# A change to a kernel

A Trainium2 kernel in raw Bass. Each change is traced through the code before it is run; then its result is given, and at the end why.

## The inputs

From the reference program:

~~~python
D_MODEL = 1024
BATCH = 1
SEQ = 512
DEPTH = 1
DEC_BATCH = 8
DEC_SEQ = 1
PAST_LEN = 2048
PAGE_SIZE = 128
H_A = 4
DK_A = 128
DV_A = 128
W_QK_A = H_A * DK_A
W_V_A = H_A * DV_A
C_CONV = 2 * W_QK_A + W_V_A
CONV_W = 4
CHUNK = 64
H_B = 8
HD_B = 64
W_B = H_B * HD_B
MOBA_BLOCK = 256
MOBA_TOPK = 3
Q_BLOCK = 64
ROPE_THETA = 500000.0
ROT_DIM = HD_B // 4
D_FF = 4 * D_MODEL
EPS = 1e-6
SPLIT_SIZES = (C_CONV, W_V_A, H_A, H_A, W_B, W_B, W_B, D_MODEL, D_MODEL)
N_IN = C_CONV + W_V_A + 2 * H_A + 3 * W_B + 2 * D_MODEL
F32 = jnp.float32
kernel_name = 'hybrid_gated_delta_moba_step'
_drawn_inputs = setup_inputs
def setup_inputs(seed: int = 0) -> dict:
    key = jax.random.key(seed)
    keys = jax.random.split(key, 20)
    n_pages = PAST_LEN // PAGE_SIZE
    n_pool = (DEC_BATCH * n_pages * 5) // 4
    def normal(k, shape, scale):
        return jax.random.normal(k, shape, F32) * scale
    def gain(k, shape):
        return 1.0 + normal(k, shape, 0.02)
    perm = jax.random.permutation(keys[4], n_pool)
    page_table = perm[:DEC_BATCH * n_pages].reshape(DEC_BATCH, n_pages).astype(jnp.int32)
    dt = jnp.exp(jax.random.uniform(keys[9], (DEPTH, H_A), F32, math.log(1e-3), math.log(1e-1)))
    return {
        'x_prompt': normal(keys[0], (BATCH, SEQ, D_MODEL), 1.0),
        'x_sample': normal(keys[1], (DEC_BATCH, DEC_SEQ, D_MODEL), 1.0),
        'cache_k': normal(keys[2], (DEPTH, n_pool, PAGE_SIZE, H_B, HD_B), 1.0),
        'cache_v': normal(keys[3], (DEPTH, n_pool, PAGE_SIZE, H_B, HD_B), 1.0),
        'page_table': page_table,
        'state_delta': normal(keys[5], (DEPTH, DEC_BATCH, H_A, DK_A, DV_A), 0.05),
        'state_conv': normal(keys[6], (DEPTH, DEC_BATCH, CONV_W - 1, C_CONV), 1.0),
        'norm1_w': gain(keys[7], (DEPTH, D_MODEL)),
        'w_in': normal(keys[8], (DEPTH, D_MODEL, N_IN), D_MODEL ** -0.5),
        'conv_w': normal(keys[10], (DEPTH, CONV_W, C_CONV), CONV_W ** -0.5),
        'a_log': jnp.log(jax.random.uniform(keys[11], (DEPTH, H_A), F32, 1.0, 16.0)),
        'dt_bias': dt + jnp.log(-jnp.expm1(-dt)),
        'delta_norm_w': gain(keys[12], (DEPTH, DV_A)),
        'w_proj_a': normal(keys[13], (DEPTH, W_V_A, D_MODEL), W_V_A ** -0.5),
        'w_proj_b': normal(keys[14], (DEPTH, W_B, D_MODEL), W_B ** -0.5),
        'w_out': normal(keys[15], (DEPTH, D_MODEL, D_MODEL), D_MODEL ** -0.5),
        'norm2_w': gain(keys[16], (DEPTH, D_MODEL)),
        'w_up': normal(keys[17], (DEPTH, D_MODEL, D_FF), D_MODEL ** -0.5),
        'w_down': normal(keys[18], (DEPTH, D_FF, D_MODEL), D_FF ** -0.5),
        'norm_f_w': gain(keys[19], (D_MODEL,)),
    }
def setup_inputs(seed=0):
    import zlib
    import numpy as np
    out = dict(_drawn_inputs(seed))
    spreads = {}
    factors = {'delta_norm_w': 65.478,
     'norm2_w': 9.353,
     'norm_f_w': 23.397,
     'cache_k': 4.447,
     'cache_v': 4.073}
    for name, (base, spread) in spreads.items():
        noise = np.random.default_rng([zlib.crc32(name.encode()), seed]).standard_normal(out[name].shape)
        drawn = base * np.exp(spread * noise) if base else spread * noise
        out[name] = jnp.asarray(drawn.astype(out[name].dtype))
    for name, factor in factors.items():
        out[name] = (out[name] * factor).astype(out[name].dtype)
    return out
~~~

## The kernel

This version passes the check below. Parts that the changes do not touch are left out, as marked.

~~~python
from contextlib import ExitStack
import numpy as np
import concourse.bass as bass
from concourse import mybir
ALU = mybir.AluOpType
ACT = mybir.ActivationFunctionType
AX = mybir.AxisListType
F32 = mybir.dt.float32
F32R = mybir.dt.float32r
I32 = mybir.dt.int32
U8 = mybir.dt.uint8
P = 128
DM = 1024
SEQ = 512
NS = 8
NT = SEQ + NS
KT = DM // P
PAST = 2048
PAGE = 128
NPAGE = PAST // PAGE
# ... lines 21 to 23 left out
HB, DB = 8, 64
# ... lines 25 to 30 left out
EPS = 1e-6
BIG = 1e30
CHUNK = 128
NCH = SEQ // CHUNK
# ... lines 35 to 49 left out
K_ID, K_ONE, K_TRI, K_CAUS, K_STRICT, K_INCT, K_LT8, K_ROPE = 0, 128, 256, 384, 512, 640, 768, 832
K_N = K_ROPE + 5 * ROT
# ... lines 52 to 59 left out
def delta_order():
    slots = [[(stage, c) for c in range(p, NCH, 2) for stage in STAGES] for p in range(2)]
# ... lines 62 to 65 left out
            order.append(slots[0][i])
        if i >= LAG:
            order.append(slots[1][i - LAG])
    return order
# ... lines 70 to 76 stand in the diff
    c[:, K_ID:K_ID + P] = np.eye(P)
    c[:, K_ONE:K_ONE + P] = 1.0
    c[:, K_TRI:K_TRI + P] = i[:, None] <= i[None, :]
    c[:, K_CAUS:K_CAUS + P] = np.where(i[None, :] <= i[:, None], 0.0, -BIG)
# ... lines 81 to 96 left out
class Link:
    def __init__(self, eng, sem):
        self.eng, self.sem, self.n = eng, sem, 0
    def __call__(self, ins):
        self.n = self.n + 1
        ins.then_inc(self.sem, 1)
        self.eng.wait_ge(self.sem, self.n)
def hybrid_step(nc, const_f, const_m, x_prompt, x_sample, cache_k, cache_v, page_table, state_delta, state_conv,
# ... lines 105 to 111 left out
    with ExitStack() as ctx:
        pos = [16512]
        def at(name, shape, dt=F32, offset=None):
            size = int(np.prod(shape[1:])) * (1 if dt == U8 else 4)
            if offset is None:
                offset = pos[0]
                pos[0] += (size + 31) // 32 * 32
            return nc.alloc_sbuf_tensor_at(name, shape, dt, offset=offset)
        w_raw = at("w_raw", [P, 4, KT, P])
        v_high = at("v_high", [P, 2, 2 * WB], F32R, pos[0] - 16384)
        v_low = at("v_low", [P, 2, 2 * WB], F32R, pos[0] - 8192)
        split_at = pos[0]
        w_high = at("w_high", [P, 2, KT, P], F32R)
        w_low = at("w_low", [P, 2, KT, P], F32R)
        sq_ = at("sqb", [P, 2, HA, DA], F32, split_at)
        wz = at("wz", [P, 2048 + 128], F32R, split_at + 4096)
# ... lines 128 to 133 stand in the diff
        probt = at("probt", [P, 2, 512], F32, ht_at + 6 * NT * 4)
        cf = at("cf", [P, K_N])
        cm = at("cm", [P, 2, LEVELS, P], U8)
        fw = at("fw", [P, R_N])
# ... lines 138 to 140 left out
        ss = at("ss", [P, 8])
        rstd = at("rstd", [P, 8])
# ... lines 143 to 147 left out
        gc = at("gc", [P, NCH, HA])
# ... lines 149 to 164 left out
        s4 = at("s4", [P, 64])
        s5 = at("s5", [P, 32])
        s6 = at("s6", [P, 32])
# ... lines 168 to 173 stand in the diff
        onb_h = at("onb_h", [P, 4, NT], F32R)
        onb_l = at("onb_l", [P, 4, NT], F32R)
        qb = at("qb", [P, NS, WB], F32, r2)
# ... lines 177 to 184 left out
        junk = at("junk", [P, DM], F32, r2 + 16640)
        xn = at("xn", [P, 2, NT], F32, r2 + 16640 + 4096)
        r1 = pos[0]
# ... lines 188 to 196 left out
        wr = at("wr", [R_N, P], F32, r1 + 28672 + 20480)
# ... lines 198 to 217 left out
        sq4 = at("sq4", [P, NCH, 2 * HA, DA], F32, d0)
        gate_b = at("gate_b", [P, 8, NT], F32, r1)
        mh = at("mh", [P, KT, NT], F32R, r1)
        ml = at("ml", [P, KT, NT], F32R, r1 + 16640)
        sga = at("sga", [P, NT], F32, r1 + 53248)
        sgb = at("sgb", [P, NT], F32, r1 + 55328)
        mx_ = at("mx_", [P, NT], F32, r1 + 57408)
        sqh = at("sqh", [P, 2, NT], F32, r1 + 33280)
# ... lines 226 to 233 stand in the diff
            return ps[0:rows, b * 512:b * 512 + n]
        def unit_ps(b):
            return ps[:, b * 1024 + 256:b * 1024 + 256 + NT]
        ident, ones = cf[:, K_ID:K_ID + P], cf[:, K_ONE:K_ONE + P]
        def sem(name):
            return ctx.enter_context(nc.semaphore(name))
# ... lines 240 to 248 stand in the diff
        a_own, v_own, g_own = sem("a_own"), sem("v_own"), sem("g_own")
        w_split_hi, w_split_lo, unit_done = sem("w_split_hi"), sem("w_split_lo"), sem("unit_done")
        unit_out = sem("unit_out")
        names = """x_squares ms_ready xt_turned ht_out xn_ready xh_out xl_out mq_turned mt_out mts_out vn_out qb_sums qb_out rope_k
            k_prod k_red conv_out silu_out tm_turned tm_out qk_turned qk_out att_sums att_max att_exp pt_turned
            pt_out att_pv onb_h_out onb_l_out sel_turned pv_done sq_out sq_red gu_ready gb_sums
            dec_in dec_n dec_t gl_in gl_out q_scaled qg_scaled k_scaled k_ready q_turned qt_out qg_turned
            qgt_out ktr_turned kt_out kk_sums an_ready qk_sums qkt_ready d_ready e_turned e_out lv_q0 lv_q1 lv_q_out0 lv_q_out1
# ... lines 257 to 263 stand in the diff
                lg_biased row_sums den_out gc_out ssr_in wz_low row_head sm_conv sm_ms sm_bd sm_decay sm_dlt sm_bdo
                sm_oms sm_on os_ready os_l inv_ready""".split(),
            "scalar": """root_ready rb_out sig_out sp_out tail_out lg_exp own_exp egc_out ssr_out wz_high wz_end sm_silu sm_root sm_bdin
                sm_t1o sm_osq sm_oroot sm_oh os_h""".split(),
            "tensor": """fw_turned rb_sums scr_turned ba_turned tail_turned sel2_turned bias_sums den_sums gc_sums sm_sums
                sm_bsums sm_kv sm_o sm_osum ss_sums""".split(),
        }
        once_sem = {engine: sem(f"{engine}_steps") for engine in once}
        once_at = {name: (engine, i) for engine, steps in once.items() for i, name in enumerate(steps)}
# ... lines 273 to 302 left out
        def split_high(act, u, base=0):
# ... lines 304 to 307 left out
            act.activation(w_high[:, u % 2], w_raw[:, s], ACT.Copy).then_inc(S_hi, 1)
# ... lines 309 to 312 left out
        def product(pe, u, out, rhs_h, rhs_l, ks=range(KT), before_k=None, first=0, whole=None):
# ... lines 314 to 327 left out
        def gate_share(n):
            return (GATES_EARLY - 1) * KT * (n + 1) // NA
        def low_done(i):
            return S["v_low_dve" if i % 2 else "v_low_pool"], i // 2 + 1
        block = ctx.enter_context(nc.Block())
        @block.sync
        def _(sp):
            sp.dma_start(cf[:], const_f).then_inc(id_landed, 16)
            for t in range(4):
                sp.dma_start(xin[:, t, :], xp[t * P:(t + 1) * P, :]).then_inc(x_landed[t], 16)
            sp.dma_start(xin[0:NS, 4, :], xs).then_inc(x_landed[4], 16)
            sp.dma_start(wr[R_N1:R_N1 + 8, :], norm1_w[0].rearrange("(t p) -> t p", p=P)).then_inc(c_landed, 16)
# ... lines 340 to 345 stand in the diff
            sp.dma_start(scr[:], state_conv[0].rearrange("b i c -> (b i) c")).then_inc(c_landed, 16)
            sp.dma_start(pt[:], page_table.rearrange("b n -> (b n)").rearrange("(o n) -> o n", o=1)).then_inc(pt_landed, 16)
            sp.dma_start(sc_sample[0, :, 0:2, :], state_conv[0, :, 1:3, :]).then_inc(stored, 16)
            sp.wait_ge(pt_landed, 16)
            npool = cache_k.shape[1]
            def stream(cache, first, base, b=None):
                for r in range(8):
# ... lines 353 to 355 left out
                    elif r >= 4 or not first:
# ... lines 357 to 376 left out
            for u in range(U_GATE + 12, U_MLP):
                load_unit(sp, u)
                if u == U_GATE + 12:
                    sp.wait_ge(S["s_out"], NCH)
                    sp.dma_start(sd_prompt[0, 0].rearrange("h d e -> d h e"), st[:, NCH % 2]).then_inc(stored, 16)
                if u == U_MERGE + 4:
                    sp.wait_ge(S["sm_outer_out"], 8)
                    sp.dma_start(sd_sample[0].rearrange("b h d e -> d (b h) e"), state[:]).then_inc(stored, 16)
                if u >= U_OUT:
                    j = u - U_OUT
                    sp.wait_ge(S["mix_ready"], j + 1)
                    sp.dma_start(ht[:, j], ht_dram[:, j]).then_inc(ht_landed, 16)
            with sp.Fori(0, 4) as g:
                for i in range(16):
                    sp.wait_ge(S_lo, g * 16 + (U_MLP + i - 3))
                    for half in range(2):
                        if i < 8:
                            src = w_up[0][512 * half:512 * half + 512, bass.ds(g * 1024 + i * P, P)]
                        else:
# ... lines 396 to 411 stand in the diff
        @block.gpsimd
        def _(g):
            g.wait_ge(S["qb_out"], NS)
            for b in range(NS):
                for r in range(8):
                    g.wait_ge(kv_landed[r % 4], b * 64 + 32 * (r // 4 + 1))
                    g.tensor_tensor(ring[:, r % 4], ring[:, r % 4], bc(qb[:, b:b + 1, :], [P, 2, WB]), ALU.mult)\
# ... lines 419 to 421 left out
            def wide(ap):
                return bc(ap.rearrange("p (h o) -> p h o", o=1), [P, HA, DA])
            values_done = [0]
            def values(n):
                for i in range(values_done[0], min(values_done[0] + n, GROUPS)):
                    if i % 2 == 0:
                        g.wait_ge(S["v_high_out"], i + 1)
                        g.tensor_tensor(v_low[:, i % 2], ring[:, i % 4].rearrange("p g c -> p (g c)"),
                                        v_high[:, i % 2].bitcast(F32), ALU.subtract).then_inc(S["v_low_pool"], 1)
                values_done[0] += n
            values(1)
            for stage, c in delta_order():
                values(VALUES.get(stage.rstrip("0123456789"), 0))
                if stage == "turn":
# ... lines 436 to 439 left out
                    g.tensor_tensor(vv, vv, wide(beta[:, c]), ALU.mult).then_inc(S["v_scaled"], 1)
# ... lines 441 to 443 left out
                    g.wait_ge(S["gl_out"], c + 1)
                    g.tensor_tensor(q, k, wide(glx[:, c, HA:]), ALU.mult).then_inc(g_own, 1)
                    g.wait_ge(g_own, c + 1)
# ... lines 447 to 452 stand in the diff
            link = Link(act, a_own)
            for t in range(5):
                n = P if t < 4 else NS
# ... lines 456 to 458 left out
                A(junk[0:n, :], xin[0:n, t, :], ACT.Square, accum_out=ss[0:n, t:t + 1]).then_inc(S["x_squares"], 1)
# ... lines 460 to 463 left out
            A(rstd[:], ss[:], ACT.Sqrt).then_inc(*did("root_ready"))
            act.wait_ge(*done("rb_sums"))
            A(rb[:], unit_ps(3), ACT.Copy).then_inc(*did("rb_out"))
            for k in range(KT):
                act.wait_ge(S["xn_ready"], k + 1)
                A(xh[:, k], xn[:, k % 2], ACT.Copy).then_inc(S["xh_out"], 1)
# ... lines 470 to 472 left out
            act.wait_ge(S["ht_out"], KT)
            act.dma_start(ht_dram, ht[:]).then_inc(ht_kept, 16)
            def turned_out(m):
# ... lines 476 to 480 left out
                A(dst, src, ACT.Copy).then_inc(S["mt_out"], 1)
# ... lines 482 to 490 left out
            for u, (kind, j, _) in enumerate(UNITS1):
# ... lines 492 to 495 left out
                if kind in "qkv":
# ... lines 497 to 499 left out
                    A(mq[:, m % 2], unit_ps(u % 2), ACT.Copy).then_inc(unit_out, 1)
                    if kind == "v":
                        act.wait_ge(unit_out, u + 1)
                        A(vnew_s[:, j], mq[:, m % 2, SEQ:NT], ACT.Copy).then_inc(S["vn_out"], 1)
                        act.wait_ge(S["vn_out"], j + 1)
                elif kind == "ba":
                    A(baf[:], unit_ps(u % 2)[0:8, :], ACT.Copy).then_inc(unit_out, 1)
                elif kind == "c":
# ... lines 508 to 513 left out
                    A(tail[:, j], unit_ps(u % 2)[:, SEQ - 3:NT], ACT.Copy).then_inc(unit_out, 1)
# ... lines 515 to 525 left out
                if u in (5, 6):
                    for b in range(4 * (u - 5), 4 * (u - 5) + 4):
                        act.wait_ge(S["qb_sums"], b + 1)
                        A(qb[:, b], bank(4 + b % 4), ACT.Copy).then_inc(S["qb_out"], 1)
                if u - 1 in m_of:
                    turned_out(m_of[u - 1])
                if u == 11:
                    act.wait_ge(S["rope_k"], 2)
                    act.dma_start(k_prompt[0, 0].rearrange("(t p) h d -> p t (h d)", p=P), mtqk[:, :, WB:])\
                        .then_inc(stored_kv, 16)
                    act.dma_start(k_sample[0].rearrange("b s h d -> (b s) (h d)"), mts[:, WB:2 * WB])\
                        .then_inc(stored_kv, 16)
                if u == 14:
# ... lines 539 to 542 left out
                    A(gt[:], gt[:], ACT.Ln, bias=1.0).then_inc(*did("sp_out"))
                if u == 15:
                    act.wait_ge(S["mt_out"], 12)
                    act.wait_ge(S["mts_out"], 12)
                    act.dma_start(v_prompt[0, 0].rearrange("(t p) h d -> p t (h d)", p=P), mtv[:])\
                        .then_inc(stored_kv, 16)
                    act.dma_start(v_sample[0].rearrange("b s h d -> (b s) (h d)"), mts[:, 2 * WB:])\
                        .then_inc(stored_kv, 16)
            def gate(n):
# ... lines 552 to 557 left out
                if n == 0:
                    act.wait_ge(ht_kept, 16)
                A((gate_a if n < 8 else gate_b)[:, n % 8], gate_ps(n), ACT.Sigmoid).then_inc(S["gate_out"], 1)
            act.wait_ge(stored_kv, 64)
# ... lines 562 to 571 left out
            def turned_probs(n):
# ... lines 573 to 576 left out
                A(probt[:, n % 2, 0:M], bank(2 + n % 2, M), ACT.Copy).then_inc(S["pt_out"], 1)
            def attention_high(c):
                act.wait_ge(S["att_pv"], HB * (c + 1))
                A(onb_h[:, :, c * P:(c + 1) * P], bank(4).rearrange("p (t c) -> p t c", t=4),
                  ACT.Copy).then_inc(S["onb_h_out"], 1)
            for n in range(NA):
# ... lines 583 to 587 left out
                A(prob[:, n % 2, 0:N], score_bank(n, N), ACT.Exp, bias=nbias[:, n % 3:n % 3 + 1],
                  accum_out=rs[:, n:n + 1]).then_inc(S["att_exp"], 1)
# ... lines 590 to 602 left out
            A(cst[:], ps[0:3 + NS, 5 * 512:5 * 512 + CC], ACT.Copy).then_inc(*did("tail_out"))
            act.wait_ge(*done("tail_out"))
            act.dma_start(sc_prompt[0, 0], cst[0:3, :]).then_inc(stored_cs, 16)
            act.dma_start(sc_sample[0, :, 2, :], cst[3:3 + NS, :]).then_inc(stored_cs, 16)
# ... lines 607 to 609 left out
            A(lg[:], lg[:], ACT.Exp, scale=ATT_SCALE).then_inc(*did("lg_exp"))
            A(own[:], own[:], ACT.Exp, scale=ATT_SCALE).then_inc(*did("own_exp"))
# ... lines 612 to 614 left out
            for c in range(NCH):
                A(sq4[:, c].rearrange("p a d -> p (a d)"), tm[:, c, 0:2 * HA * DA], ACT.Square).then_inc(S["sq_out"], 1)
# ... lines 617 to 619 left out
            A(qks[:], qks[:], ACT.Sqrt).then_inc(*did("ssr_out"))
            A(wz[:, 0:2048].rearrange("p (b g a h) -> p b g a h", b=NS, g=NPAGE, a=2)[:, :, :, 0],
              lg[:].rearrange("p b h g -> p b g h"), ACT.Copy).then_inc(*did("wz_high"))
            A(wz[:, 2048:], cf[:, K_ONE:K_ONE + P], ACT.Copy).then_inc(*did("wz_end"))
# ... lines 624 to 626 left out
            def values(n):
                for i in range(values_done[0], min(values_done[0] + n, GROUPS)):
# ... lines 629 to 631 left out
                    A(v_high[:, i % 2], ring[:, i % 4].rearrange("p g c -> p (g c)"), ACT.Copy)\
                        .then_inc(S["v_high_out"], 1)
# ... lines 634 to 640 left out
            for stage, c in delta_order():
# ... lines 642 to 656 left out
                elif stage == "turn":
                    act.wait_ge(S["q_turned"], c + 1)
                    A(Dm[:, p], by_head(bank(4 + 2 * p)), ACT.Copy).then_inc(S["qt_out"], 1)
                    act.wait_ge(S["ktr_turned"], c + 1)
                    A(Em[:, p], by_head(bank(5 + 2 * p)), ACT.Copy).then_inc(S["kt_out"], 1)
                    act.wait_ge(S["qg_turned"], c + 1)
                    A(qgt[:, p], by_head(bank(p)), ACT.Copy).then_inc(S["qgt_out"], 1)
                elif stage == "start":
                    act.wait_ge(S["e_turned"], c + 1)
                    A(Em[:, p], by_head(bank(4 + 2 * p)), ACT.Copy).then_inc(S["e_out"], 1)
                elif stage.startswith("left"):
                    act.wait_ge(S[f"lv_q{p}"], n_lv)
                    A(sq_[:, p], by_head(bank(p)), ACT.Copy).then_inc(S[f"lv_q_out{p}"], 1)
                elif stage == "inverse_k":
                    act.wait_ge(S["wt_sums"], c + 1)
                    A(Dm[:, p], by_head(bank(p)), ACT.Copy).then_inc(S["wt_out"], 1)
                elif stage == "new_v":
# ... lines 674 to 676 left out
                    A(vnew[:], by_head(bank(4 + 2 * p)), ACT.Copy).then_inc(S["vn_new"], 1)
                elif stage == "new_state":
                    act.wait_ge(S["o_sums"], c + 1)
                    A(sq_[:, p], by_head(bank(5 + 2 * p)), ACT.Square).then_inc(S["osq_out"], 1)
                elif stage == "normalise":
                    act.wait_ge(S["on_ms"], c + 1)
                    A(on_st[:, p], on_st[:, p], ACT.Sqrt).then_inc(S["on_root"], 1)
                elif stage == "keep_out":
                    act.wait_ge(S["on_gated"], c + 1)
                    if c == 0:
                        act.wait_ge(stored_cs, 32)
                    A(ona_h[:, :, c * P:(c + 1) * P], An[:, p], ACT.Copy).then_inc(S["ona_h_out"], 1)
# ... lines 689 to 691 left out
            act.wait_ge(S["ona_l_out"], NCH)
            act.dma_start(state[:], state_delta[0].rearrange("b h d e -> d (b h) e")).then_inc(st_landed, 16)
            act.wait_ge(S["on_turned"], NCH)
            act.wait_ge(S["vb_turned"], NS)
# ... lines 696 to 699 left out
            A(s1[:], cvs[:, 0:8, :].rearrange("p t b -> p (t b)"), ACT.Square).then_inc(*did("sm_silu"))
            gate(8)
            act.wait_ge(*done("sm_ms"))
            A(s1[:], s1[:], ACT.Sqrt).then_inc(*did("sm_root"))
# ... lines 704 to 708 left out
            A(knt[:], bank(5, DA, 32), ACT.Copy).then_inc(*did("sm_t1o"))
# ... lines 710 to 712 left out
            A(s1[:, 0:32], bank(4, 32), ACT.Square).then_inc(*did("sm_osq"))
            gate(14)
            act.wait_ge(*done("sm_oms"))
            A(s2[:, 0:32], s2[:, 0:32], ACT.Sqrt).then_inc(*did("sm_oroot"))
            act.wait_ge(*done("sm_on"))
            A(ona_h[:, :, SEQ:NT], s3[:, 0:32].rearrange("p (h b) -> p h b", h=HA), ACT.Copy).then_inc(*did("sm_oh"))
            act.wait_ge(*done("os_ready"))
            A(onb_h[:, :, SEQ:NT], s4[:, 0:32].rearrange("p (c b) -> p c b", c=4), ACT.Copy).then_inc(*did("os_h"))
            gate(15)
            for j in range(8):
                split_high(act, U_MERGE + j + 2)
                act.wait_ge(S["mix_ready"], j + 1)
                A(mh[:, j], mx_[:], ACT.Copy).then_inc(S["mh_out"], 1)
            for j in range(8):
                split_high(act, U_OUT + j + 2)
                act.wait_ge(S["h_out"], j + 1)
                if j >= 2:
                    act.wait_ge(S["ssum_ready"], j - 1)
                A(sqh[:, j % 2], ht[:, j], ACT.Square).then_inc(S["sq2_out"], 1)
                A(xh[:, j], ht[:, j], ACT.Copy, scale=fw[:, R_N2 + j:R_N2 + j + 1]).then_inc(S["hx_h"], 1)
            def mlp(g, last=False):
                for i in range(16):
                    if 1 <= i <= 8:
                        act.wait_ge(S["uu_ready"], g * 8 + i)
                        A(mh[:, i - 1], uu[:, (i - 1) % 2], ACT.Copy).then_inc(S["uh_out"], 1)
                    if not (last and i >= 14):
                        split_high(act, U_MLP + i + 2, g * 16)
                    if i < 8:
                        act.wait_ge(unit_done, g * 16 + (U_MLP + i + 1))
# ... lines 742 to 757 stand in the diff
            TT, TS, STT = v.tensor_tensor, v.tensor_scalar, v.scalar_tensor_tensor
            link(v.memset(ba[:], 0.0))
            v.memset(ss[:], 1.0).then_inc(S["ms_ready"], 1)
            for k in range(KT):
                v.wait_ge(S["xt_turned"], k + 1)
                v.tensor_copy(ht[:, k], unit_ps(k % 3)).then_inc(S["ht_out"], 1)
            v.wait_ge(S["ms_ready"], 1)
            v.wait_ge(S["x_squares"], 5)
            TS(ss[:], ss[:], 1.0 / DM, EPS, ALU.mult, ALU.add).then_inc(S["ms_ready"], 1)
            v.wait_ge(*done("root_ready"))
            v.reciprocal(rstd[:], rstd[:]).then_inc(*did("rstd_ready"))
            v.wait_ge(*done("fw_turned"))
            v.tensor_copy(fw[:], ps[:, 1024:1024 + R_N]).then_inc(*did("fw_out"))
            v.wait_ge(*done("fw_out"))
            v.wait_ge(*done("rb_out"))
            for k in range(KT + 1):
                if k < KT:
# ... lines 775 to 778 left out
                    STT(xn[:, k % 2], ht[:, k], fw[:, R_N1 + k:R_N1 + k + 1], rb[:], ALU.mult, ALU.mult)\
# ... lines 780 to 787 left out
            for i in range(3):
                ins = v.tensor_copy(xp4[:, :, :, i],
                                    bank(6, 12 * 24).rearrange("p (t b i) -> p t b i", t=12, i=3)[:, :, :, i])
                if i == 2:
# ... lines 792 to 798 stand in the diff
            def reduce_keys(n0, n):
                for i in range(n0, n0 + n):
                    b, r = divmod(i, 8)
                    v.wait_ge(S["k_prod"], i + 1)
                    v.tensor_reduce(lg[:, b, :, 2 * r:2 * r + 2].rearrange("p h g -> p g h"),
                                    ring[:, i % 4].rearrange("p g (h d) -> p g h d", d=DB), AX.X, ALU.add)\
                        .then_inc(S["k_red"], 1)
            rope = cf[:, K_ROPE:].rearrange("p (t c) -> p t c", t=5)
# ... lines 807 to 820 left out
            def conv(j):
# ... lines 822 to 830 left out
                STT(c, x[:, 3:3 + SEQ], w[3], c, ALU.mult, ALU.add).then_inc(S["conv_out"], 1)
            n_red = 0
            for u, (kind, j, _) in enumerate(UNITS1):
# ... lines 834 to 875 left out
                if u == 15:
# ... lines 877 to 882 left out
                    TS(nbeta[:], beta[:], -1.0, None, ALU.mult).then_inc(*did("gate_ready"))
# ... lines 884 to 890 left out
            def sums_inverse(n):
# ... lines 892 to 895 left out
                TS(dg[:, n % 2], ident, rrs[:, n % 2:n % 2 + 1], None, ALU.mult).then_inc(S["diag_out"], 1)
# ... lines 897 to 1029 left out
                v.tensor_copy(o_s[:, :, b], bank(2 + b % 2, 4)).then_inc(S["vb_out"], 1)
            lows(1)
            for stage, c in delta_order():
# ... lines 1033 to 1099 left out
                elif stage == "keep_out":
# ... lines 1101 to 1105 left out
                    v.wait_ge(S["ona_h_out"], c + 1)
# ... lines 1107 to 1116 left out
            v.tensor_reduce(cvs[:], xp4[:], AX.X, ALU.add).then_inc(*did("sm_conv"))
# ... lines 1118 to 1120 left out
            TS(s1[:], bank(4, 64), EPS, None, ALU.add).then_inc(*did("sm_ms"))
# ... lines 1122 to 1131 left out
            TT(s1[0:NS, 32:64].rearrange("r (b h) -> r b h", b=NS),
               bc(beta[0:NS, 4:5, :], [NS, NS, HA]), eye3, ALU.mult).then_inc(*did("sm_bd"))
# ... lines 1134 to 1158 left out
            TS(s2[:, 0:32], bank(5, 32), 1.0 / DA, EPS, ALU.mult, ALU.add).then_inc(*did("sm_oms"))
# ... lines 1160 to 1167 left out
            v.wait_ge(S["vb_out"], NS)
# ... lines 1169 to 1188 left out
            for j in range(8):
# ... lines 1190 to 1197 left out
                TT(mx_[:], sga[:], sgb[:], ALU.add).then_inc(S["mix_ready"], 1)
# ... lines 1199 to 1203 left out
            for j in range(8):
                v.wait_ge(unit_done, U_OUT + j + 1)
                v.wait_ge(ht_landed, 16 * (j + 1))
                TT(ht[:, j], unit_ps((U_OUT + j) % 2), ht[:, j], ALU.add).then_inc(S["h_out"], 1)
                split_low(v, U_OUT + j + 2)
                v.wait_ge(S["sq2_out"], j + 1)
                if j == 0:
                    v.wait_ge(stored, 48)
                    v.tensor_copy(ssum[:], sqh[:, 0]).then_inc(S["ssum_ready"], 1)
                else:
                    v.wait_ge(S["ssum_ready"], j)
                    TT(ssum[:], ssum[:], sqh[:, j % 2], ALU.add).then_inc(S["ssum_ready"], 1)
# ... lines 1216 to 1220 left out
            v.reciprocal(rb[:], rb[:]).then_inc(*did("inv_ready"))
            v.wait_ge(*done("inv_ready"))
            def mlp(g, last=False):
                for i in range(16):
# ... lines 1225 to 1228 left out
                    if i >= 8:
                        j = i - 8
                        v.wait_ge(unit_done, g * 16 + (U_MLP + i + 1))
                        TT(ht[:, j], unit_ps((U_MLP + i) % 2), ht[:, j], ALU.add).then_inc(S["h_out"], 1)
                    if not (last and i >= 14):
                        split_low(v, U_MLP + i + 2, g * 16)
                    if i < 8:
# ... lines 1236 to 1255 stand in the diff
            def turn4(dst_bank, srcs, n=P):
                for i, s in enumerate(srcs):
                    last = tr(bank(dst_bank)[:, i * P:(i + 1) * P], s, ident)
                return last
            pe.wait_ge(id_landed, 16)
            for t in range(5):
                pe.wait_ge(x_landed[t], 16)
            for k in range(KT):
                if k >= 3:
                    pe.wait_ge(S["ht_out"], k - 2)
                for t in range(5):
                    n = P if t < 4 else NS
# ... lines 1268 to 1274 stand in the diff
                n = P if t < 4 else NS
                last = mm(unit_ps(3)[:, t * P:t * P + n], bc(rstd[0:n, t:t + 1], [n, P]),
                          cf[0:n, K_ID:K_ID + n], start=True, stop=True, skip_group_check=True)
            last.then_inc(*did("rb_sums"))
            pe.wait_ge(*done("rb_out"))
            for t in range(12):
                last = tr(bank(6)[:, t * 24:(t + 1) * 24], scr[:, t * P:(t + 1) * P], cf[0:24, K_ID:K_ID + 24])
            last.then_inc(*did("scr_turned"))
            def turn_moba(m):
# ... lines 1284 to 1294 left out
                tr(bank(6, P, NS), mq[:, m % 2, SEQ:NT], ident).then_inc(S["mq_turned"], 1)
# ... lines 1296 to 1302 left out
            for u, (kind, j, _) in enumerate(UNITS1):
# ... lines 1304 to 1306 left out
                if u == 0:
                    pe.wait_ge(S["ht_out"], KT)
# ... lines 1309 to 1365 left out
            def turn_probs(n):
                pe.wait_ge(S["diag_out"], n + 1)
# ... lines 1368 to 1374 left out
            def pv_prompt(n):
# ... lines 1376 to 1382 left out
                for t in range(q_t + 1):
                    last = mm(bank(4)[rows, (h // 2) * P:(h // 2 + 1) * P], mtv[:, t, h * DB:(h + 1) * DB],
                              probt[:, n % 2, t * P:(t + 1) * P], start=(t == 0), stop=(t == q_t),
                              skip_group_check=True)
# ... lines 1387 to 1428 left out
            mm(bank(6, 128)[:, 64:128], cf[0:NS, K_ONE:K_ONE + P], s2[0:NS, :], start=True, stop=True,
               skip_group_check=True).then_inc(*did("den_sums"))
# ... lines 1431 to 1444 left out
            def values(n):
                for g in range(values_done[0], min(values_done[0] + n, GROUPS)):
# ... lines 1447 to 1453 left out
                    for i in range(2):
                        first = (b * NPAGE + 2 * r + i) * 2 * HB
# ... lines 1456 to 1470 left out
            for stage, c in delta_order():
# ... lines 1472 to 1524 left out
                elif stage == "new_v":
                    pe.wait_ge(S["wt_out"], c + 1)
                    pe.wait_ge(S["v_scaled"], c + 1)
# ... lines 1528 to 1544 left out
            pe.wait_ge(S["on_gated"], NCH)
            pe.wait_ge(S["vb_out"], NS)
            gate(8)
            pe.wait_ge(*done("sm_silu"))
            mm(bank(4, 64), ones, s1[:], start=True, stop=True).then_inc(*did("sm_sums"))
            gate(9)
            pe.wait_ge(*done("sm_bd"))
            mm(bank(6, 64), cf[0:NS, K_ONE:K_ONE + P], s1[0:NS, :], start=True, stop=True).then_inc(*did("sm_bsums"))
            gate(10)
            pe.wait_ge(*done("sm_decay"))
            for b in range(NS):
                for h in range(HA):
                    n = b * HA + h
                    last = mm(bank(7)[:, n:n + 1], state[:, n], s6[:, n:n + 1], start=True, stop=True,
                              skip_group_check=True)
# ... lines 1560 to 1563 left out
            tr(bank(4, P, 32), s5[:], ident).then_inc(S["sm_t1"], 1)
            tr(bank(5, P, 32), s6[:], ident).then_inc(S["sm_t1"], 1)
# ... lines 1566 to 1574 left out
            for b in range(NS):
                for h in range(HA):
                    n = b * HA + h
                    last = mm(bank(4)[:, n:n + 1], state[:, n], cvs[:, h, b:b + 1], start=True, stop=True,
                              skip_group_check=True)
# ... lines 1580 to 1583 left out
            mm(bank(5, 32), ones, s1[:, 0:32], start=True, stop=True).then_inc(*did("sm_osum"))
# ... lines 1585 to 1595 left out
            for j in range(8):
                u = U_OUT + j
                pe.wait_ge(S_lo, u + 1)
                if j >= 2:
                    pe.wait_ge(S["h_out"], j - 1)
# ... lines 1601 to 1604 left out
            def mlp(g):
                for i in range(16):
                    u = U_MLP + i
                    pe.wait_ge(S_lo, g * 16 + (u + 1))
                    if i < 2 or i >= 10:
                        pe.wait_ge(S["h_out"], g * 8 + (7 + i if i < 2 else 8 + i - 9))
# ... lines 1611 to 1617 left out
                    if i == 0 and isinstance(g, int):
                        pe.wait_ge(S["ssum_ready"], 8)
                        for a, b in ((0, 256), (256, NT)):
                            last = mm(unit_ps(2)[:, a:b], ones, ssum[:, a:b], start=True, stop=True)
                        last.then_inc(*did("ss_sums"))
# ... lines 1623 to 1637 stand in the diff
_OUTS = [(1, SEQ, DM), (NS, 1, DM), (1, 1, SEQ, HB, DB), (1, 1, SEQ, HB, DB), (1, 1, HA, DA, DA),
         (1, 1, CW - 1, CC), (1, NS, 1, HB, DB), (1, NS, 1, HB, DB), (1, NS, HA, DA, DA), (1, NS, CW - 1, CC)]
def kernel(**inputs):
# ... lines 1641 to 1650 left out
    for i, shape in enumerate(_OUTS):
# ... lines 1652 to 1655 left out
~~~

## The check

Each version is built for the chip and then run in the instruction-level simulator with its race detector on. The run must end, and the outputs must be finite and agree with the reference within bounds. A version can fail by a data race, a semaphore race, a deadlock, NaN or inf, wrong values, a read of memory that it has not written, or a refusal by the build. The simulator fills memory that was never written with NaN and refuses most reads of bytes that still belong to an earlier tile. The race detector takes semaphore waits and drains, with what follows from them, as order. Queue order serves between TensorE's matmuls and transposes, except in the row-tile case below; on another engine it does not order a compute instruction's write after an earlier compute instruction's read, whatever the distance. It also counts as data races, when nothing orders them, two engines on one PSUM bank and 32-partition quadrant, reads included; two matmuls from different row tiles of one tiling mode into one bank and quadrant; and two Pool instructions in which different Q7 cores both read or both write the same 16 partitions, the cores being counted from each operand's start partition. A wait on an engine's compute instruction covers its earlier compute instructions. Most reads of SBUF or PSUM bytes last written under another tensor's name are refused, padding included.

## Change 1, to the kernel above

~~~diff
--- before.py
+++ after.py
@@ -70,7 +70,7 @@
 GROUPS = NS * NPAGE // 2
 RED_STEP0 = 6
 RED_T1 = 2 * (N1 - RED_STEP0)
-R_N1, R_N2, R_CW, R_DN, R_N = 0, 8, 16, 64, 65
+R_N1, R_N2, R_CW, R_DN, R_NF, R_N = 0, 8, 16, 64, 65, 73
 def constants():
     i = np.arange(P)
     c = np.zeros((P, K_N), np.float32)
@@ -128,6 +128,8 @@
         vb1 = at("vb1", [P, WB], F32, split_at + 12800)
         xh = at("xh", [P, KT, NT], F32R)
         xl = at("xl", [P, KT, NT], F32R)
+        hw = at("hw", [P, KT, NT], F32, split_at + 16384)
+        yy = at("yy", [P, 4, DM], F32, split_at + 16384 + 16640)
         ht_at = pos[0]
         ht = at("ht", [P, KT, NT])
         gate_a = at("gate_a", [P, 8, NT], F32, ht_at)
@@ -168,6 +170,7 @@
         o_s = at("o_s", [P, 4, NS])
         on_st = at("on_st", [P, 2, HA])
         rb = at("rb", [P, NT])
+        eps = at("eps", [P, 1])
         r2 = pos[0]
         ona_h = at("ona_h", [P, 4, NT], F32R)
         ona_l = at("ona_l", [P, 4, NT], F32R)
@@ -226,8 +229,7 @@
         ssum = at("ssum", [P, NT], F32, r1 + 37440)
         rel = at("rel", [P, 2, NT], F32, r1 + 39520)
         uu = at("uu", [P, 2, NT], F32, r1 + 43680)
-        wf = at("wf", [P, DM], F32, r1 + 61568)
-        yy = at("yy", [P, 2, DM], F32, r1 + 65664)
+        ys = at("ys", [NS, DM], F32, r1 + 61568)
         assert r1 + 82208 <= 229376, r1 + 82208
         ps = ctx.enter_context(nc.psum_tensor("ps", [P, 8 * 512], F32))
         def bank(b, n=512, rows=P):
@@ -240,9 +242,9 @@
         def bc(ap, shape):
             return ap.broadcast_to(shape)
         (c_landed, x_landed0, x_landed1, x_landed2, x_landed3, x_landed4, pt_landed, st_landed, stored, stored_kv,
-         stored_cs, wf_landed, ht_kept, ht_landed, id_landed) = [sem(n) for n in (
+         stored_cs, ht_kept, ht_landed, id_landed) = [sem(n) for n in (
             "c_landed", "x_landed0", "x_landed1", "x_landed2", "x_landed3", "x_landed4", "pt_landed", "st_landed",
-            "stored", "stored_kv", "stored_cs", "wf_landed", "ht_kept", "ht_landed", "id_landed")]
+            "stored", "stored_kv", "stored_cs", "ht_kept", "ht_landed", "id_landed")]
         x_landed = [x_landed0, x_landed1, x_landed2, x_landed3, x_landed4]
         w_landed = [sem(f"w_landed{i}") for i in range(4)]
         kv_landed = [sem(f"kv_landed{i}") for i in range(4)]
@@ -257,7 +259,7 @@
             lv_e0 lv_e1 lv_e_out0 lv_e_out1 lv_d0 lv_d1 lv_d_out0 lv_d_out1 wt_sums wt_out vn_sums vn_new o_sums s_sums s_out osq_out on_ms on_root
             on_ready on_turned on_gated ona_h_out ona_l_out sm_t1 sm_outer sm_outer_out gate_out mix_ready
             mh_out ml_out h_out sq2_out ssum_ready hx_h hx_l rel_out relsq_out uu_ready uh_out ul_out yt_turned
-            y_sq y_ms y_root y_out v_scaled vb_masked vb_turned vb_out diag_out v_high_out v_low_pool v_low_dve""".split()
+            sqf_out hw_out sumf_out yf_sums yf_root yf_inv ys_out ys_done y_act y_dve eps_in v_scaled vb_masked vb_turned vb_out diag_out v_high_out v_low_pool v_low_dve""".split()
         S = {n: sem(n) for n in names}
         once = {
             "vector": """rstd_ready fw_out scr_out masks_out pre_zero rope_q ba_out own_out sp_in gate_ready sel_red bias_ready
@@ -340,6 +342,7 @@
             sp.dma_start(wr[R_N2:R_N2 + 8, :], norm2_w[0].rearrange("(t p) -> t p", p=P)).then_inc(c_landed, 16)
             sp.dma_start(wr[R_CW:R_CW + 48, :], conv_w[0].rearrange("i (t p) -> (i t) p", p=P)).then_inc(c_landed, 16)
             sp.dma_start(wr[R_DN:R_DN + 1, :], delta_norm_w).then_inc(c_landed, 16)
+            sp.dma_start(wr[R_NF:R_NF + 8, :], norm_f_w.rearrange("(t p) -> t p", p=P)).then_inc(c_landed, 16)
             sp.dma_start(cmf[:], const_m.rearrange("p (a l c) -> p a l c", a=2, l=LEVELS)).then_inc(c_landed, 16)
             sp.dma_start(alog[:], bc(a_log, [P, HA])).then_inc(c_landed, 16)
             sp.dma_start(dtb[:], bc(dt_bias, [P, HA])).then_inc(c_landed, 16)
@@ -396,16 +399,12 @@
                             src = w_down[0][bass.ds(g * 1024 + 512 * half, 512), (i - 8) * P:(i - 7) * P]
                         sp.dma_start(w_raw[:, (U_MLP + i) % 4, 4 * half:4 * half + 4, :],
                                      src.rearrange("(k p) m -> p k m", p=P)).then_inc(w_landed[(U_MLP + i) % 4], 16)
-            sp.wait_ge(S["ona_h_out"], NCH)
-            sp.dma_start(wf[:], bc(norm_f_w.rearrange("(o n) -> o n", o=1), [P, DM])).then_inc(wf_landed, 16)
-            for t in range(5):
-                sp.wait_ge(S["y_out"], t + 1)
-                if t < 4:
-                    sp.dma_start(y_prompt[0, t * P:(t + 1) * P, :], yy[:, t % 2]).then_inc(stored, 16)
-                else:
-                    sp.dma_start(y_sample.rearrange("b s d -> (b s) d"), yy[0:NS, 0]).then_inc(stored, 16)
-                if t < 3:
-                    sp.wait_ge(stored, 16 * (4 + t))
+            sp.wait_ge(S["y_dve"], 1)
+            sp.dma_start(y_prompt[0, 3 * P:4 * P, :], yy[:, 3]).then_inc(stored, 16)
+            sp.wait_ge(S["ys_done"], 1)
+            sp.dma_start(y_sample.rearrange("b s d -> (b s) d"), ys[:]).then_inc(stored, 16)
+            sp.wait_ge(S["y_dve"], 2)
+            sp.dma_start(y_prompt[0, P:2 * P, :], yy[:, 1]).then_inc(stored, 16)
             sp.wait_ge(stored, 16 * 8)
             sp.wait_ge(stored_kv, 16 * 4)
             sp.wait_ge(stored_cs, 16 * 2)
@@ -447,6 +446,9 @@
                     g.wait_ge(S["ktr_turned"], c + 1)
                     g.tensor_tensor(k, k, wide(ckb[:, c]), ALU.mult).then_inc(S["k_ready"], 1)
             values(GROUPS)
+            g.wait_ge(S["ys_out"], 1)
+            g.wait_ge(S["yf_inv"], 2)
+            g.tensor_tensor(ys[:], ys[:], bc(rstd[0:NS, 4:5], [NS, DM]), ALU.mult).then_inc(S["ys_done"], 1)
         @block.scalar
         def _(act):
             A = act.activation
@@ -742,16 +744,29 @@
                         A(rel[:, i % 2], unit_ps((U_MLP + i) % 2), ACT.Relu).then_inc(S["rel_out"], 1)
                         act.wait_ge(S["rel_out"], g * 8 + (i + 1))
                         A(rel[:, i % 2], rel[:, i % 2], ACT.Square).then_inc(S["relsq_out"], 1)
+                    if last and i >= 8:
+                        j = i - 8
+                        act.wait_ge(S["h_out"], 8 + 3 * 8 + j + 1)
+                        if j >= 2:
+                            act.wait_ge(S["sumf_out"], j - 1)
+                        A(sqh[:, j % 2], ht[:, j], ACT.Square).then_inc(S["sqf_out"], 1)
+                        A(hw[:, j], ht[:, j], ACT.Copy, scale=fw[:, R_NF + j:R_NF + j + 1]).then_inc(S["hw_out"], 1)
             with act.Fori(0, 3) as g:
                 mlp(g)
+            act.wait_ge(S["eps_in"], 1)
+            A(rstd[:, 5:6], eps[:], ACT.Sqrt)
             mlp(3, True)
-            for t in range(5):
-                n = P if t < 4 else NS
-                act.wait_ge(S["yt_turned"], t + 1)
-                A(rel[:].rearrange("p a n -> p (a n)")[0:n, 0:DM], ps[0:n, (t % 4) * 1024:(t % 4) * 1024 + DM],
-                  ACT.Square, accum_out=ss[0:n, t:t + 1]).then_inc(S["y_sq"], 1)
-                act.wait_ge(S["y_ms"], t + 1)
-                A(rstd[0:n, t:t + 1], ss[0:n, t:t + 1], ACT.Sqrt).then_inc(S["y_root"], 1)
+            act.wait_ge(S["yt_turned"], 1)
+            A(ys[:], ps[0:NS, 2048:2048 + DM], ACT.Copy).then_inc(S["ys_out"], 1)
+            act.wait_ge(S["yf_sums"], 1)
+            A(rstd[:, 0:4], ps[:, 1024:1028], ACT.Sqrt, bias=eps[:], scale=1.0 / DM).then_inc(S["yf_root"], 1)
+            A(rstd[0:NS, 4:5], ps[0:NS, 1028:1029], ACT.Sqrt, bias=eps[0:NS], scale=1.0 / DM).then_inc(S["yf_root"], 1)
+            act.wait_ge(S["yf_inv"], 2)
+            for i, (t, turned, first) in enumerate(((0, 3, 0), (2, 4, 2048))):
+                act.wait_ge(S["yt_turned"], turned)
+                A(yy[:, t], ps[:, first:first + DM], ACT.Copy, scale=rstd[:, t:t + 1]).then_inc(S["y_act"], 1)
+                act.wait_ge(S["y_act"], i + 1)
+                act.dma_start(y_prompt[0, t * P:(t + 1) * P, :], yy[:, t]).then_inc(stored, 16)
         @block.vector
         def _(v):
             link = Link(v, v_own)
@@ -792,7 +807,7 @@
                     ins.then_inc(*did("scr_out"))
                 else:
                     link(ins)
-            v.wait_ge(c_landed, 16 * 8)
+            v.wait_ge(c_landed, 16 * 9)
             v.tensor_copy(cm[:], cmf[:]).then_inc(*did("masks_out"))
             v.wait_ge(*done("scr_out"))
             v.memset(pre[:, :, 0:3], 0.0).then_inc(*did("pre_zero"))
@@ -1236,20 +1251,24 @@
                         v.wait_ge(S["relsq_out"], g * 8 + (i + 1))
                         TT(uu[:, i % 2], rel[:, i % 2], rb[:], ALU.mult).then_inc(S["uu_ready"], 1)
                         v.wait_ge(S["uu_ready"], g * 8 + (i + 1))
+                    if last and i >= 8:
+                        v.wait_ge(S["sqf_out"], i - 7)
+                        if i == 8:
+                            v.tensor_copy(ssum[:], sqh[:, 0]).then_inc(S["sumf_out"], 1)
+                        else:
+                            v.wait_ge(S["sumf_out"], i - 8)
+                            TT(ssum[:], ssum[:], sqh[:, i % 2], ALU.add).then_inc(S["sumf_out"], 1)
+            v.memset(eps[:], EPS).then_inc(S["eps_in"], 1)
             with v.Fori(0, 3) as g:
                 mlp(g)
             mlp(3, True)
-            v.wait_ge(wf_landed, 16)
-            for t in range(5):
-                n = P if t < 4 else NS
-                v.wait_ge(S["y_sq"], t + 1)
-                TS(ss[0:n, t:t + 1], ss[0:n, t:t + 1], 1.0 / DM, EPS, ALU.mult, ALU.add).then_inc(S["y_ms"], 1)
-                v.wait_ge(S["y_root"], t + 1)
-                link(v.reciprocal(rstd[0:n, t:t + 1], rstd[0:n, t:t + 1]))
-                if t >= 2:
-                    v.wait_ge(stored, 16 * (2 + t))
-                STT(yy[0:n, t % 2], ps[0:n, (t % 4) * 1024:(t % 4) * 1024 + DM], rstd[0:n, t:t + 1], wf[0:n, :],
-                    ALU.mult, ALU.mult).then_inc(S["y_out"], 1)
+            v.wait_ge(S["yf_root"], 2)
+            v.reciprocal(rstd[:, 0:4], rstd[:, 0:4]).then_inc(S["yf_inv"], 1)
+            v.reciprocal(rstd[0:NS, 4:5], rstd[0:NS, 4:5]).then_inc(S["yf_inv"], 1)
+            v.wait_ge(S["yf_inv"], 2)
+            for t, turned, first in ((3, 2, 3072), (1, 5, 1024)):
+                v.wait_ge(S["yt_turned"], turned)
+                TS(yy[:, t], ps[:, first:first + DM], rstd[:, t:t + 1], None, ALU.mult).then_inc(S["y_dve"], 1)
         @block.tensor
         def _(pe):
             mm, tr = pe.matmul, pe.transpose
@@ -1268,7 +1287,7 @@
                     last = tr(unit_ps(k % 3)[:, t * P:t * P + n], xin[0:n, t, k * P:(k + 1) * P], cf[0:n, K_ID:K_ID + n])
                 last.then_inc(S["xt_turned"], 1)
             pe.wait_ge(S["ht_out"], KT)
-            pe.wait_ge(c_landed, 16 * 8)
+            pe.wait_ge(c_landed, 16 * 9)
             tr(ps[:, 1024:1024 + R_N], wr[:], cf[0:R_N, K_ID:K_ID + R_N]).then_inc(*did("fw_turned"))
             pe.wait_ge(*done("rstd_ready"))
             for t in range(5):
@@ -1623,15 +1642,27 @@
             mlp(0)
             with pe.Fori(1, 4) as g:
                 mlp(g)
-            pe.wait_ge(S["h_out"], 8 + 32)
+            def turn_rows(t, first, ks):
+                n = P if t < 4 else NS
+                for k in ks:
+                    last = tr(ps[0:n, first + k * P:first + (k + 1) * P], hw[:, k, t * P:t * P + n], ident)
+                return last
+            pe.wait_ge(S["hw_out"], 7)
+            for t, first in ((4, 2048), (3, 3072), (0, 0)):
+                turn_rows(t, first, range(7))
+            pe.wait_ge(S["hw_out"], 8)
+            for t, first in ((4, 2048), (3, 3072), (0, 0)):
+                turn_rows(t, first, (7,)).then_inc(S["yt_turned"], 1)
+            pe.wait_ge(S["sumf_out"], 8)
             for t in range(5):
                 n = P if t < 4 else NS
-                if t == 4:
-                    pe.wait_ge(S["y_out"], 1)
-                for k in range(KT):
-                    col = (t % 4) * 1024 + k * P
-                    last = tr(ps[0:n, col:col + P], ht[:, k, t * P:t * P + n], ident)
-                last.then_inc(S["yt_turned"], 1)
+                last = mm(ps[0:n, 1024 + t:1025 + t], ssum[:, t * P:t * P + n], cf[:, K_ONE:K_ONE + 1],
+                          start=True, stop=True, skip_group_check=True)
+            last.then_inc(S["yf_sums"], 1)
+            pe.wait_ge(S["ys_out"], 1)
+            turn_rows(2, 2048, range(KT)).then_inc(S["yt_turned"], 1)
+            pe.wait_ge(S["yf_root"], 2)
+            turn_rows(1, 1024, range(KT)).then_inc(S["yt_turned"], 1)
 _INS = ["x_prompt", "x_sample", "cache_k", "cache_v", "page_table", "state_delta", "state_conv", "norm1_w", "w_in",
         "conv_w", "a_log", "dt_bias", "delta_norm_w", "w_proj_a", "w_proj_b", "w_out", "norm2_w", "w_up", "w_down",
         "norm_f_w"]
~~~

### Trace

1. The hunks in order.
 - R_NF takes fw/wr rows 65 to 72, so R_N becomes 73.
 - `hw` and `yy` go to split_at+16384, over `xh` and `xl`. `eps` is new. `wf` and the old `yy` leave, and `ys` sits at r1+61568.
 - `wf_landed` leaves, and new semaphores (`sqf_out` to `eps_in`) replace four.
 - SP gains a ninth `c_landed` DMA and new final stores.
 - Pool scales `ys`.
 - ACT squares and weights `ht` in the last MLP group, then does the roots and two row tiles.
 - Vector waits for 9 constants, sums the squares, inverts, and does two row tiles.
 - PE transposes `hw` in five parts and forms the row sums at PSUM columns 1024 to 1028.

2. Does the constant count hold? The printed `c_landed` DMAs are norm1, norm2, conv_w, delta_norm, cmf, alog, dtb and scr, which makes 8. With norm_f there are 9. Both waits become 16 * 9, and any partial wait would sit in lines left out. `wr` rows 65..72 land before `tr(ps[:, 1024:1024 + R_N], wr[:], cf[0:R_N, ...])`, with 73 rows in and 73 columns out, inside one bank. The copy to `fw` takes the same R_N.

3. Space: `fw` grows from 260 to 292 bytes, so from 288 to 320 padded, and `eps` adds 32. Thus r1 moves up 64 bytes against the printed assert. The total cannot be formed, and the growth is small.

4. Do `hw` and `yy` overwrite live `xh` and `xl`? w_high and w_low take 8192 bytes each, so split_at+16384 is exactly `xh`. hw is 8*520*4 = 16640 bytes, the size of `xh`, and yy's 16384 bytes fit in `xl`'s 16640. The first `hw[:, 0]` write waits for h_out 33, which Vector posts after unit_done of i=8 in group 3. PE finishes matmuls in program order, as the Trainium skill's TensorE page states, so i=0..7, the last users of `xh` and `xl`, are complete. `yy` comes later still.

5. Are the h_out counts right? The out phase gives 8 and groups 0..2 give 24, so j=0 needs 33, j=3 needs 36 and j=7 needs 40. The code waits for 8 + 24 + j + 1, the same values.

6. Is the square ring safe? ACT writes sqh[:, 0] at j=0 and sqh[:, 1] at j=1. At j=2 it waits for sumf_out 1, the copy that read slot 0. At j=7 it waits for 6, the add of j=5. Vector at i=8 waits for sqf_out 1, at i=9 for sqf_out 2 and sumf_out 1, and at i=15 for 8 and 7. Old readers of `sqh` are Vector's out-phase adds, earlier than the h_out ACT has waited for. The old reader of `ssum` is PE's mlp(0) matmul, many PE completions before unit_done of i=8.

7. Can ACT and Vector block each other? ACT at i does split_high(i+2) and then waits for h_out of i. Vector posts that h_out before split_low(i+2) and before its sqf_out wait. PE unit i needs the low part made at i-2 and, from i=10, the h_out of i-2. There is no cycle at i=8 or 13, and at 14 and 15 the splits are skipped on both sides.

8. `eps`: Vector's memset posts eps_in before its loop, and ACT waits after its own. The write to rstd column 5 is read by nobody afterwards, and columns 0..4 are separate.

9. PSUM of the early transposes. After hw_out 7, PE writes columns 2048.. (banks 4, 5), 3072.. (banks 6, 7) and 0.. (banks 0, 1). Unit 14 is evacuated by then, since hw_out 7 follows h_out 39. Unit 15 may still be read by Vector from `unit_ps((U_MLP + 15) % 2)`. Index 1 is columns 1280..1799, banks 2 and 3, which the early set avoids. Index 0 is columns 256..775, banks 0 and 1, which the t=0 transposes would hit. So U_MLP must be even.

10. Is U_MLP even? Its definition is left out. The loops give U_MERGE + 8 = U_OUT and U_OUT + 8 = U_MLP, and gates run 0..15, so the parity is that of the first unit list, whose lines are not printed. A count by width (12 moba, 12 conv, 4 for the delta gate, 1 ba) would be 29, odd, unless the list is padded or packed otherwise. Nothing printed shows the list, so this stays open. It is the one place where the early start rests on a hidden constant.

11. Later PSUM writes: the sums at 1024..1028 wait for sumf_out 8, after h_out 40, so unit 15 is read in either parity. Each sum is one complete matmul into its own column, so the cleared bits of the others do no harm. ACT reads all rows of 1024..1027 and rows 0..7 of 1028, exactly those written. t=2 overwrites 2048.. after ys_out 1, and t=1 overwrites 1024.. after yf_root 2, which covers both root reads.

12. yt_turned: t=4 gives 1, t=3 gives 2, t=0 gives 3, t=2 gives 4 and t=1 gives 5. ACT waits for 3 at column 0 and 4 at 2048; Vector waits for 2 at 3072 and 5 at 1024. All match. While ACT reads banks 0, 1 or 4, 5, Vector reads 6, 7 or 2, 3, so no bank is shared. Each k=7 transpose waits for hw_out 8.

13. Inversion: Vector waits for yf_root 2, inverts columns 0..3 and rows 0..7 of column 4, then waits for yf_inv 2 itself. ACT and Pool wait for 2 as well. Pool waits for ys_out 1 before the in-place product in SBUF, and SP waits for ys_done before storing.

14. Stores: `stored` had 3 early increments. SP adds 3 and ACT 2, which is 8, the final 16 * 8. Vector's earlier wait for 48 precedes, by dependence, every new store, so only the first three can meet it. ACT waits for y_act before each DMA. All four prompt tiles and the sample rows are written.

15. Values: transposing ht * w and scaling rows by 1/sqrt(sum/DM + eps) equals the removed formula. The sums use `ssum` over all 8 feature tiles and a ones column over 128 partitions.

16. Weighing: every printed count, overlay and bank hand-off closes. The riskiest new access is the t=0 transpose into banks 0 and 1 while Vector may read unit 15. Its printed guard, hw_out 7, is enough only with even U_MLP. The reserved use of 1024.. until sumf_out 8 fits a last unit in banks 2 and 3. The forecast is a pass, with a PSUM race as the main alternative.

Verdict before the run: it passes the check (chance of passing: 66 in 100).

### Result

The version failed with a data race.

~~~text
PsumBankConflict: PSUM bank conflict (core 0): DVE READ(ps) and the earlier PE WRITE(ps) both use PSUM bank 0, partitions 0-31, and nothing orders them: the earlier instruction is PE instruction #7292 and engine DVE is only synchronized with PE instructions through #7274.
Prior Instruction I-11836 :  PE Matmult out=[dt.float32@ps_set+384:[[4096, 128], [1, 128]]] in=[dt.float32@cf_64_set:[[912, 128], [1, 128]], dt.float32@hw_59_set+1560:[[4160, 128], [1, 128]]] start_tensor_calc=True stop_tensor_calc=True is_transpose=True tile_size=(128, 128) tile_position=(0, 0) 
Current Instruction I-5267 : DVE TensorTensor wait:S[unit_done]>=125 out=[dt.float32@ht_61_set+3640:[[4160, 128], [1, 520]]] in=[dt.float32@ps_set+256:[[4096, 128], [1, 520]], dt.float32@ht_61_set+3640:[[4160, 128], [1, 520]]] op=AluOpType.add  update:S[h_out]++1
~~~

## Trying a fix

Steps 9 and 10 name this fault. `unit_done`>=125 with `ht` offset 3640 (j=7, i=15) gives `U_MLP` = 61, odd. PE #7292 is the t=0, k=3 transpose at column 384. The early tile must use columns 1024 to 2047; sums and t=1 take columns from 0.

~~~diff
--- before.py
+++ after.py
@@ -760,8 +760,8 @@
             A(ys[:], ps[0:NS, 2048:2048 + DM], ACT.Copy).then_inc(S["ys_out"], 1)
             act.wait_ge(S["yf_sums"], 1)
-            A(rstd[:, 0:4], ps[:, 1024:1028], ACT.Sqrt, bias=eps[:], scale=1.0 / DM).then_inc(S["yf_root"], 1)
-            A(rstd[0:NS, 4:5], ps[0:NS, 1028:1029], ACT.Sqrt, bias=eps[0:NS], scale=1.0 / DM).then_inc(S["yf_root"], 1)
+            A(rstd[:, 0:4], ps[:, 0:4], ACT.Sqrt, bias=eps[:], scale=1.0 / DM).then_inc(S["yf_root"], 1)
+            A(rstd[0:NS, 4:5], ps[0:NS, 4:5], ACT.Sqrt, bias=eps[0:NS], scale=1.0 / DM).then_inc(S["yf_root"], 1)
             act.wait_ge(S["yf_inv"], 2)
-            for i, (t, turned, first) in enumerate(((0, 3, 0), (2, 4, 2048))):
+            for i, (t, turned, first) in enumerate(((0, 3, 1024), (2, 4, 2048))):
                 act.wait_ge(S["yt_turned"], turned)
                 A(yy[:, t], ps[:, first:first + DM], ACT.Copy, scale=rstd[:, t:t + 1]).then_inc(S["y_act"], 1)
@@ -1267,5 +1267,5 @@
             v.reciprocal(rstd[0:NS, 4:5], rstd[0:NS, 4:5]).then_inc(S["yf_inv"], 1)
             v.wait_ge(S["yf_inv"], 2)
-            for t, turned, first in ((3, 2, 3072), (1, 5, 1024)):
+            for t, turned, first in ((3, 2, 3072), (1, 5, 0)):
                 v.wait_ge(S["yt_turned"], turned)
                 TS(yy[:, t], ps[:, first:first + DM], rstd[:, t:t + 1], None, ALU.mult).then_inc(S["y_dve"], 1)
@@ -1649,13 +1649,13 @@
                 return last
             pe.wait_ge(S["hw_out"], 7)
-            for t, first in ((4, 2048), (3, 3072), (0, 0)):
+            for t, first in ((4, 2048), (3, 3072), (0, 1024)):
                 turn_rows(t, first, range(7))
             pe.wait_ge(S["hw_out"], 8)
-            for t, first in ((4, 2048), (3, 3072), (0, 0)):
+            for t, first in ((4, 2048), (3, 3072), (0, 1024)):
                 turn_rows(t, first, (7,)).then_inc(S["yt_turned"], 1)
             pe.wait_ge(S["sumf_out"], 8)
             for t in range(5):
                 n = P if t < 4 else NS
-                last = mm(ps[0:n, 1024 + t:1025 + t], ssum[:, t * P:t * P + n], cf[:, K_ONE:K_ONE + 1],
+                last = mm(ps[0:n, t:t + 1], ssum[:, t * P:t * P + n], cf[:, K_ONE:K_ONE + 1],
                           start=True, stop=True, skip_group_check=True)
             last.then_inc(S["yf_sums"], 1)
@@ -1663,5 +1663,5 @@
             turn_rows(2, 2048, range(KT)).then_inc(S["yt_turned"], 1)
             pe.wait_ge(S["yf_root"], 2)
-            turn_rows(1, 1024, range(KT)).then_inc(S["yt_turned"], 1)
+            turn_rows(1, 0, range(KT)).then_inc(S["yt_turned"], 1)
 _INS = ["x_prompt", "x_sample", "cache_k", "cache_v", "page_table", "state_delta", "state_conv", "norm1_w", "w_in",
         "conv_w", "a_log", "dt_bias", "delta_norm_w", "w_proj_a", "w_proj_b", "w_out", "norm2_w", "w_up", "w_down",
~~~

Unit 14 leaves banks 2 and 3 before `hw_out` 7, so the t=0 transposes are safe there. Banks 0 and 1 are written again only after `sumf_out` 8, which follows Vector's read of unit 15. Root reads and both row readers move with their producers, and no count or allocation changes. The remaining risk is a second fault in the tail, hidden by this race, such as an old use of bytes under `ys`; a pass is likely. Chance of passing: 87 in 100.

The patched version passed the check.

The pass bears out the new places: t = 0 at 1024, the sums and t = 1 from column 0. The patch cures the fault and gives up no overlap or part of the change; the patched version was not run on a chip. "The early tile must use columns 1024 to 2047" is too strong: keeping the old columns and waiting for `hw_out` 8 before t = 0 would also order it, with less overlap.

## Why change 1 failed

The rule is in the message and in the Trainium skill's PSUM page: two engines on one bank and quadrant need an order. Before the change `pe.wait_ge(S["h_out"], 8 + 32)` stood before the first tail transpose, so every unit had been read, whichever slot it used. On a chip (not run) an overlap raises `PSUM_COLLISION` with wrong reads, and an early transpose overwrites unread sums.

The trace in hindsight. Step 10 went wrong. Step 9 had reduced the case to one condition, "U_MLP must be even", and step 10 counted 29 units, "odd, unless the list is padded", then left the matter open. The sum was not finished: 29 + 16 + 8 + 8 = 61, odd.

The unit lists are left out, but the printed constants give the same count, and the 61 from the message settles it. N_IN is 5640, which is 44 full widths of 128 and 8 columns for `ba`: 45 units, 16 of them gates. `split_high(act, U_MERGE + j + 2)` and `split_high(act, U_OUT + j + 2)`, each over 8 trips, give the two eights.

Step 16 then took the placement of the sums at 1024 as evidence for the even case, which trusts the layout under test. Its claim that every printed "bank hand-off closes" is false for the t = 0 transposes. Step 11 holds for either parity.

To carry over. When a tail reuses ping-pong PSUM slots before the last unit has been read, work out the last unit's slot from the total unit count, and check that the wait used covers the reader of that very slot. Where one engine reads both slots, as Vector does here, a wait for the last unit's own reader serves for either slot.
